# A change to a kernel

A Trainium2 kernel in raw Bass. Each change is traced through the code before it is run; then its result is given, and at the end why.

## The inputs

From the reference program:

~~~python
D_MODEL = 1024
BATCH = 1
SEQ = 2048
DEPTH = 1
D_MIX = D_MODEL
HG_HEADS = 4
HG_DK = 64
HG_DV = 64
HG_WIDTH = HG_HEADS * HG_DV
HG_CHUNK = 64
POOL_WINDOWS = (2, 4, 8, 16)
POOL_GROUPS = len(POOL_WINDOWS)
POOL_GDIM = 64
POOL_WIDTH = POOL_GROUPS * POOL_GDIM
ATT_HEADS = 8
ATT_KV_HEADS = 2
ATT_HDIM = 64
ATT_WIDTH = ATT_HEADS * ATT_HDIM
WINDOW = 128
ATT_BLOCK = WINDOW
D_FF = 2816
CONV_WIDTH = 3
EPS = 1e-6
IN_COLS = (HG_HEADS * HG_DK, HG_HEADS * HG_DK, HG_WIDTH, HG_WIDTH, POOL_WIDTH,
           ATT_WIDTH, ATT_KV_HEADS * ATT_HDIM, ATT_KV_HEADS * ATT_HDIM)
IN_SPLITS = tuple(int(s) for s in np.cumsum(IN_COLS)[:-1])
D_IN = sum(IN_COLS)
kernel_name = 'hymba_style_hybrid_block'
_drawn_inputs = setup_inputs
def setup_inputs(seed: int = 0) -> dict:
    key = jax.random.key(seed)
    ks = jax.random.split(key, 20)
    def nrm(k, shape, scale):
        return jax.random.normal(k, shape, jnp.float32) * scale
    return {
        'x': nrm(ks[0], (BATCH, SEQ, D_MODEL), 1.0),
        'c': nrm(ks[1], (BATCH, D_MODEL), 1.0),
        'w_ada': nrm(ks[2], (DEPTH, D_MODEL, 6 * D_MODEL), D_MODEL ** -0.5),
        'b_ada': nrm(ks[3], (DEPTH, 6 * D_MODEL), 0.01),
        'g_pre_mix': 1.0 + nrm(ks[4], (DEPTH, D_MODEL), 0.1),
        'g_post_mix': 1.0 + nrm(ks[5], (DEPTH, D_MODEL), 0.1),
        'w_in': nrm(ks[6], (DEPTH, D_MODEL, D_IN), D_MODEL ** -0.5),
        'hg_lb_logits': nrm(ks[7], (DEPTH, HG_HEADS * HG_DK), 1.0),
        'hg_norm': 1.0 + nrm(ks[8], (DEPTH, HG_DV), 0.1),
        'pool_w': nrm(ks[9], (DEPTH, POOL_GROUPS, POOL_GDIM, POOL_GDIM), POOL_GDIM ** -0.5),
        'pool_scale': 1.0 + nrm(ks[10], (DEPTH, POOL_WIDTH), 0.1),
        'attn_sinks': nrm(ks[11], (DEPTH, ATT_HEADS), 1.0),
        'w_out': nrm(ks[12], (DEPTH, D_MIX, D_MODEL), D_MIX ** -0.5),
        'g_pre_ffn': 1.0 + nrm(ks[13], (DEPTH, D_MODEL), 0.1),
        'g_post_ffn': 1.0 + nrm(ks[14], (DEPTH, D_MODEL), 0.1),
        'w_up': nrm(ks[15], (DEPTH, D_MODEL, 2 * D_FF), D_MODEL ** -0.5),
        'conv_w': nrm(ks[16], (DEPTH, CONV_WIDTH, 2 * D_FF), CONV_WIDTH ** -0.5),
        'conv_b': nrm(ks[17], (DEPTH, 2 * D_FF), 0.01),
        'w_down': nrm(ks[18], (DEPTH, D_FF, D_MODEL), D_FF ** -0.5),
    }
def setup_inputs(seed=0):
    import zlib
    import numpy as np
    out = dict(_drawn_inputs(seed))
    spreads = {}
    factors = {'b_ada': 3.644, 'attn_sinks': 8.0, 'conv_b': 8.0}
    for name, (base, spread) in spreads.items():
        noise = np.random.default_rng([zlib.crc32(name.encode()), seed]).standard_normal(out[name].shape)
        drawn = base * np.exp(spread * noise) if base else spread * noise
        out[name] = jnp.asarray(drawn.astype(out[name].dtype))
    for name, factor in factors.items():
        out[name] = (out[name] * factor).astype(out[name].dtype)
    return out
~~~

## The kernel

This version passes the check below. Parts that the changes do not touch are left out, as marked.

~~~python
import concourse.bass as bass
from concourse import mybir
from contextlib import ExitStack
P = 128
D = 1024
S = 2048
BT = 512
NB = S // BT
TT = BT // P
KD = D // P
DIN = 2048
FF = 2816
NFF = FF // P
FH = (8, 8, 6)
J0 = (0, 8, 16)
HH, HD = 4, 64
CH = 64
NC = BT // CH
AH, AD = 8, 64
# ... lines 20 to 22 left out
LEVELS = (32, 16, 8, 4, 2, 1)
E_ = 16 + BT
UK = 8
RING = 4
# ... lines 27 to 42 left out
ADA_AFTER = {0: 4, 2: 5, 3: 6, 5: 7, 7: 8, 8: 9, 9: 10, 10: 11}
ADA_SLOT = ((0, 1), (2, 3), (4, 5), (6, 7), (0, 1), (2, 3), (8, 0), (1, 3), (8, 0), (1, 3), (0, 8), (1, 7))
ADA_BANK = 3
FILL_BANK = 7
FILL = {0: (13, 4, 8), 1: (14, 0, 2), 2: (14, 2, 5), 3: (14, 5, 8), 4: (15, 0, 2), 5: (15, 2, 4), 6: (15, 4, 6), 7: (15, 6, 8)}
# ... lines 48 to 54 stand in the diff
            ks, pair = kts[u % 4], kts[u % 4] + kts[u % 4 ^ 1]
            return False, (min(ks) - min(pair)) * 512, len(ks) * 512
    return True, (u % 2) * P, P
class Steps:
    def __init__(self, eng, sem, base=0):
# ... lines 60 to 64 left out
def hymba_block(nc, x, c, w_ada, b_ada, g_pre_mix, g_post_mix, w_in, hg_norm, pool_w, pool_scale,
# ... lines 66 to 79 left out
    split_w = nc.dram_tensor("split_w", [UNITS, P, 2, UK * P], fp32, kind="Internal").ap()
    ctx = ExitStack()
    with ctx:
        def sb(name, shape, dt=fp32, at=ctx):
            return at.enter_context(nc.sbuf_tensor(name, shape, dt))
# ... lines 85 to 91 left out
        xts = ExitStack()
        ATT = sb("ATT", [P, TT, 2, AH // 2, P], f32r, xts)
        xts.close()
# ... lines 95 to 97 left out
        ident = sb("ident", [P, P])
        ones = sb("ones", [P, P])
        hgmask = sb("hgmask", [P, len(LEVELS), P // 2])
# ... lines 101 to 103 left out
        VT = sb("VT", [P, 91])
        CW = sb("CW", [P, 4, 2 * NFF])
        MOD = sb("MOD", [P, 48])
        AB = sb("AB", [P, 2, 2, KD])
        GC = sb("GC", [P, 2, KD])
# ... lines 109 to 121 stand in the diff
        oh = sb("oh", [P, 2, TT])
        ss = sb("ss", [P, 4, TT])
        rs = sb("rs", [P, 4, TT])
        halo = sb("halo", [P, 2 * NFF, 2])
        KT = sb("KT", [P, 2, WIN + BT])
# ... lines 127 to 133 left out
        nrm = ExitStack()
        XN = sb("XN", [P, TT, D], fp32, nrm)
        nrm.close()
        mix = ExitStack()
        def mb(name, shape, dt=fp32):
            return sb(name, shape, dt, mix)
        GT = mb("GT", [P, TT, 256])
        KDT = mb("KDT", [P, TT, 256])
        O = mb("O", [P, TT, 256])
        R = mb("R", [P, 2, BT])
        fst = ExitStack()
        F = sb("F", [P, 2, BT], fp32, fst)
        fst.close()
        PV = mb("PV", [P, 2, 16 + BT])
# ... lines 148 to 154 stand in the diff
        QE = mb("QE", [P, 2, BT])
        AQ = mb("AQ", [P, AH // 2, BT])
        early = ExitStack()
        UT = sb("UT", [P, 3, BT], fp32, early)
        KG = sb("KG", [P, 2, BT], fp32, early)
        ZB = sb("ZB", [P, 2, 2 * BT], fp32, early)
        wide = ExitStack()
        AWZ = sb("AWZ", [P, 4, 512], fp32, wide)
        wide.close()
        ZR = sb("ZR", [P, 2, 2 * TT, P // 2], fp32, early)
        early.close()
        late = ExitStack()
        SM = sb("SM", [P, 3, 4, 2 * WIN], fp32, late)
        PT = sb("PT", [P, 2, 2, 4, P], fp32, late)
        late.close()
        res = ExitStack()
        XR = sb("XR", [P, TT, D], fp32, res)
        res.close()
        mix.close()
        ffn = ExitStack()
# ... lines 175 to 183 left out
        ffn.close()
        pre = ExitStack()
# ... lines 186 to 188 left out
        sb("B_A_place", [P, 2 * BT + TT * HH * P], fp32, pre)
# ... lines 190 to 192 left out
        AWT = sb("AWT", [P, 4, 512], fp32, pre)
        pre.close()
        gk = ExitStack()
        AWG = sb("AWG", [P, 4, 512], fp32, gk)
# ... lines 197 to 203 stand in the diff
        ada_bank = lambda e: e if e < ADA_PRE else ADA_BANK
        unit_bank = lambda u, first: FILL_BANK if u >= 12 else u % ADA_BANK if first else u % RING
        ps = ctx.enter_context(nc.psum_tensor("ps", [P, 8, 512], fp32))
# ... lines 207 to 213 stand in the diff
        s = {n: sem(n) for n in names}
        def split_place(u):
            chan, start, n = place(u)
            q = (u // 2) % 2
# ... lines 218 to 223 left out
        def _(sp):
            def rows(dst, p0, src, n):
                sp.dma_start(stage[p0:p0 + n, dst, :], src.rearrange("l (r q) -> (l r) q", q=P)).then_inc(s["params"], 16)
# ... lines 227 to 235 left out
            def load(slot, src, kt):
                sp.dma_start(raw[:, slot, 0:kt, :], src).then_inc(s[f"raw{slot}"], 16)
# ... lines 238 to 253 left out
            sp.dma_start(sink[:], attn_sinks.to_broadcast([P, AH])).then_inc(s["params2"], 16)
# ... lines 255 to 263 left out
            def keep(u, row=None):
                n = 2 * UK * P if width(u) == UK * P else width(u)
                dst = split_w[u if row is None else row]
                src = wt[:, u % RING, :, :, :].rearrange("p a k n -> p a (k n)").bitcast(fp32)
                if n == 2 * UK * P:
                    sp.dma_start(dst, src).then_inc(s[f"kept{u % RING}"], 16)
                else:
                    sp.dma_start(dst[:, :, 0:n], src[:, :, 0:n]).then_inc(s[f"kept{u % RING}"], 16)
            def rows_of(u, i=None):
                src = split_w[u:u + 1] if i is None else split_w[ds(i * 4 + u, 1)]
                return src.rearrange("u p a n -> p (u a) n")
# ... lines 275 to 289 left out
            def first_block():
# ... lines 291 to 323 left out
                sp.wait_ge(s["qe_ready"], 1)
# ... lines 325 to 328 left out
                for f in range(3):
                    for i in range(FH[f] // 2):
                        for v in range(2):
                            col = i * 256 + J0[f] * P + v * FF
                            load_pair(i * 2 + OFF_UP[f] // 2 + v, w_up_d[:, :, col:col + 256])
# ... lines 334 to 374 left out
        def _(pool):
            step = Steps(pool, s["pool_steps"])
            step(pool.memset(ones[:], 1.0))
            step(pool.memset(ident[:], 0.0))
            step(pool.affine_select(out=ident[:], in_=ident[:], compare_op=ALU.not_equal, fill=1.0, base=0,
# ... lines 380 to 384 left out
            step(pool.memset(hgmask[:], 0.0))
            for l, w in enumerate(LEVELS):
                v = hgmask[:, l, :].rearrange("p (n w) -> p n w", w=w)
                n = P // (2 * w)
                step(pool.memset(v, 1.0))
                step(pool.affine_select(out=v, in_=v, compare_op=ALU.is_ge, fill=0.0, base=0,
# ... lines 391 to 396 stand in the diff
                                    pattern=[[0, 4], [1, 2 * WIN]], channel_multiplier=-1))
            step(pool.affine_select(out=bands, in_=bands, compare_op=ALU.is_ge, fill=NEG, base=WIN,
                                    pattern=[[0, 4], [-1, 2 * WIN]], channel_multiplier=1))
            step(pool.memset(bmask[:, 1, :, 0:WIN], NEG))
            step(pool.memset(identb[:], 0.0))
            step(pool.affine_select(out=identb[:], in_=identb[:], compare_op=ALU.not_equal, fill=1.0, base=0,
# ... lines 403 to 411 stand in the diff
                step(pool.memset(nwcol[sl, i // 2:i // 2 + 1], float(-w)))
                step(pool.memset(invw[sl, i // 2:i // 2 + 1], 1.0 / w))
            step(pool.iota(corr[:], pattern=[[0, 2], [1, 16]], base=1, channel_multiplier=0,
                           allow_small_or_imprecise_dtypes=True))
            step(pool.memset(halo[:], 0.0))
# ... lines 417 to 421 left out
            def low(base, u):
                src, hi, lo = split_place(u)
                pool.wait_ge(s["w_hi"], base + (u + 1))
                pool.tensor_tensor(lo, src, hi.bitcast(fp32), ALU.subtract).then_inc(s["w_lo"], 1)
# ... lines 426 to 438 left out
        def _(pe):
            mm, tr = nc.tensor.matmul, nc.tensor.transpose
            def fenced(sem_, value):
                pe.wait_ge(sem_, value)
                pe.sem_inc(s["pe_fence"], 1)
            pe.wait_ge(s["ident_ready"], 1)
            pe.wait_ge(s["params"], 16 * 9)
            tr(ps[:, 1, 0:91], stage[0:91, 0, :], ident[0:91, 0:91]).then_inc(s["stage_tr"], 1)
            def ada_rows(e):
                for h in range(2):
                    slot, use = ada_use(e, h)
                    pe.wait_ge(s[f"ada{slot}"], 16 * use)
                    for j in range(4):
                        ins = mm(ps[32 * j:32 * j + 32, ada_bank(e), :], CA[:, 4 * h + j, :], AW[slot][:, j, :],
                                 start=(h == 0), stop=(h == 1))
                ins.then_inc(s["ada_mm"], 1)
            def ada_columns(e):
                pe.wait_ge(s["ada_taken"], e + 1)
                bank = ada_bank(e)
                for n in range(4):
                    ins = mm(ps[:, bank, n:n + 1], RB(e)[:, n * P:n * P + P], sel[:], start=True, stop=True)
                ins.then_inc(s["ada_col"], 1)
            def prep_tiles(k):
                for t in range(TT):
                    ins = tr(ps[:, 4 + k % 4, t * P:t * P + P], XN[:, t, k * P:k * P + P], ident[:])
# ... lines 464 to 476 left out
            for k in range(4, KD):
                pe.wait_ge(s["t32_ready"], k - 3)
                prep_tiles(k)
                if k == 4:
                    pe.wait_ge(s["params2"], 16 * 6)
                    pe.wait_ge(s["ab_ready"], 1)
                    for i in (1, 2):
                        tr(ps[:, i, 256:344], stage[0:88, i, :], ident[0:88, 0:88]).then_inc(s["stage_tr"], 1)
            def gate_rows(i):
                pe.wait_ge(s["dg_ready"], i + 1)
                mm(ps[:, G_BANKS[i], :], ones[:], DG[:, 4 * i:4 * i + 4, :].rearrange("p a n -> p (a n)"),
                   start=True, stop=True).then_inc(s["g_mm"], 1)
            def one_block(b, first):
# ... lines 490 to 496 left out
                def k_tile(slot, k, bank):
                    w = wh[:, slot, k, :]
                    mm(ps[:, bank, :], w, hTh[:, k, :], start=(k == 0), stop=False)
                    mm(ps[:, bank, :], w, hTl[:, k, :], start=False, stop=False)
                    ins = mm(ps[:, bank, :], wl[:, slot, k, :], hTh[:, k, :], start=False, stop=(k == KD - 1))
# ... lines 502 to 509 left out
                def product_tm(u, n, ks, ph, parts, first, last, bank_free=None):
                    flat = lambda w, j: w[:, u % RING, :, :].rearrange("p k n -> p (k n)")[:, j * 512:j * 512 + 512]
                    for t in range(TT):
                        if bank_free:
                            pe.wait_ge(s[bank_free[0]], bank_free[1] + t)
                        for j, k in enumerate(ks):
                            h, l = parts(k, t)
                            f, e = first and j == 0, last and j == len(ks) - 1
                            mm(ps[:, 4 * n + t, :], h, flat(wh, j), start=f, stop=False)
                            mm(ps[:, 4 * n + t, :], l, flat(wh, j), start=False, stop=False)
                            ins = mm(ps[:, 4 * n + t, :], h, flat(wl, j), start=False, stop=e)
# ... lines 521 to 523 left out
                def k_tiles(u, k0, k1, halfway=None):
                    if k0 == 0:
# ... lines 526 to 528 left out
                        elif u == 12:
                            pe.wait_ge(s["level_taken"], b * 13 + 11)
# ... lines 531 to 548 left out
                def transposed(k, bank, tiles):
                    for t in tiles:
                        ins = tr(ps[:, bank, t * P:t * P + P], XN[:, t, k * P:k * P + P], ident[:])
                    return ins
                def token_major(xs, src, level=0):
                    if level:
                        pe.wait_ge(s["level_taken"], b * 13 + (2 * level + 1))
                    for x_, f in zip(xs, src):
                        pe.wait_ge(s["tok_taken"], b * 7 + (x_ - 1)) if x_ > 1 else None
                        for i in range(4):
                            ins = tr(ps[:, 6 + x_ % 2, i * P:i * P + P], f(i), ident[:])
                        ins.then_inc(s["tok_tr"], 1)
# ... lines 561 to 586 stand in the diff
                    pe.wait_ge(s["ab_ready"], 1)
                    pe.wait_ge(s["stage_taken"], 3)
                def scores(x_):
                    t, hh = x_ % 4, x_ // 4
                    if x_ >= 2:
                        pe.wait_ge(s["es_ready"], b * 8 + (x_ - 1))
                    kind = bmask[:, 1 if t == 0 else 0, :, :].rearrange("p h n -> p (h n)")
                    for par in range(2):
                        mm(ps[:, 2 * (x_ % 2) + par, :], identb[:], kind, start=True, stop=False)
                    for j in range(2):
                        for par in range(2):
                            r = slice(64 * par, 64 * par + 64)
                            ins = mm(ps[:, 2 * (x_ % 2) + par, j * 256:j * 256 + 256], AQ[r, 2 * hh + j, t * P:t * P + P],
                                     KT[r, hh, t * P:t * P + 256], start=False, stop=(j == 1))
                    ins.then_inc(s["s_mm"], 1)
                def chunk_states():
                    fenced(s["level_taken"], b * 13 + 9)
                    for n in range(NC):
                        r = slice(64 * (n % 2), 64 * (n % 2) + 64)
                        for h in range(HH):
                            col = (n // 2) * P + (h // 2) * 64
                            ins = mm(ps[64 * (h % 2):64 * (h % 2) + 64, 4 + n % 2, col:col + 64],
                                     KDT[r, n // 2, h * 64:h * 64 + 64], VH[r, n // 2, h * 64:h * 64 + 64],
                                     start=True, stop=True)
                    ins.then_inc(s["dstate_mm"], 1)
# ... lines 612 to 645 left out
                pe.wait_ge(s["state_ready"], b * 8 + 8)
# ... lines 647 to 651 left out
                def pooling():
                    fenced(s["pool_ready"], b + 1)
                    for a in range(2):
                        for q in range(2):
                            r = slice(64 * q, 64 * q + 64)
                            ins = mm(ps[r, 6 + a, :], PW[r, a, r], R[r, a, :], start=True, stop=True)
                    ins.then_inc(s["pool_mm"], 1)
                def recurrence():
                    place = lambda t, h: (4 + h % 2, slice(t * P + (h // 2) * 64, t * P + (h // 2) * 64 + 64))
# ... lines 661 to 669 stand in the diff
                            r = slice(64 * (h % 2), 64 * (h % 2) + 64)
                            for par in range(2):
                                cidx = 2 * t + par
                                ins = mm(ps[64 * par:64 * par + 64, bank, cols],
                                         QE[r, h // 2, cidx * CH:cidx * CH + CH], SS[r, cidx, h // 2, :],
                                         start=False, stop=(t == TT - 1 and h >= 2))
                    ins.then_inc(s["hgo_mm"], 1)
                def transposed_probs(x_):
# ... lines 678 to 680 left out
                    else:
                        pe.wait_ge(s["hgo_taken"], b * 2 + 2)
                    for g in range(2):
                        for n in range(4):
                            ins = tr(ps[:, 4 + g, n * P:n * P + P],
                                     SM[:, x_ % 3, n, g * P:g * P + P], ident[:])
                        ins.then_inc(s["p_tr"], 1)
                def weighted_values(x_):
# ... lines 689 to 691 left out
                    for g in range(2):
                        pe.wait_ge(s["p_copied"], b * 16 + (2 * x_ + g + 1))
                        for par in range(2):
                            ins = mm(ps[64 * par:64 * par + 64, 6, 0:256], VA[:, t + g, hh * 64:hh * 64 + 64],
                                     PT[:, x_ % 2, g, 2 * par:2 * par + 2, :].rearrange("p n q -> p (n q)"),
                                     start=(g == 0), stop=(g == 1))
                    ins.then_inc(s["pv_mm"], 1)
                fenced(s["level_taken"], b * 13 + 13)
# ... lines 700 to 720 left out
                def last_out_units():
                    flat = lambda w, v, j: w[:, (OFF_OUT + v) % RING, :, :].rearrange("p k n -> p (k n)")[:, j * 512:j * 512 + 512]
                    for t in range(TT):
                        for v in (6, 7):
                            if t == 0:
                                weights(OFF_OUT + v)
                            for j, k in enumerate(OUT_K[v % 4]):
                                h, l = mixed(k, t)
                                mm(ps[:, 4 + t, :], h, flat(wh, v, j), start=False, stop=False)
                                mm(ps[:, 4 + t, :], l, flat(wh, v, j), start=False, stop=False)
                                ins = mm(ps[:, 4 + t, :], h, flat(wl, v, j), start=False, stop=(v == 7 and j == 1))
# ... lines 732 to 736 left out
                pe.wait_ge(s["o_ready"], b + 1)
                for a in range(2):
                    for t in range(TT):
                        ins = tr(ps[:, 4 + a, t * P:t * P + P], O[:, t, a * P:a * P + P], ident[:])
                    ins.then_inc(s["hgt_tr"], 1)
# ... lines 742 to 772 left out
                for f in range(3):
                    with pe.Fori(0, FH[f] // 2) as i:
                        def bank(u):
# ... lines 776 to 821 left out
        def _(act):
            act.preload_act_table_set("natural_log_exp_and_others")
            def high(u):
                src, hi, _ = split_place(u)
                act.activation(hi, src, ACT.Copy).then_inc(s["w_hi"], 1)
# ... lines 827 to 864 left out
            def one_block(b, first):
# ... lines 866 to 900 left out
                def prep(z, k):
                    act.wait_ge(s["prep_tr"], b * 16 + (8 if z else 16) + k + 1)
                    bank = k if z else 4 + k % 4
# ... lines 904 to 917 left out
                act.activation(T1[:], T1[:], ACT.Ln, bias=ones[:, 0:1]).then_inc(s["softplus"], 1)
# ... lines 919 to 932 left out
                act.activation(QE[:], QE[:], ACT.Ln, bias=ones[:, 0:1]).then_inc(s["q_softplus"], 1)
# ... lines 934 to 948 left out
                def token_tile(x_, dst):
                    act.wait_ge(s["tok_tr"], b * 7 + x_ + 1)
                    act.activation(dst, ps[:, 6 + x_ % 2, :], ACT.Copy).then_inc(s["tok_taken"], 1)
# ... lines 952 to 1004 left out
                act.wait_ge(s["tok_taken"], b * 7 + 7)
# ... lines 1006 to 1008 left out
                act.activation(flatT2, flatT2, ACT.Ln, bias=ones[:, 0:1]).then_inc(s["g_softplus"], 1)
# ... lines 1010 to 1013 left out
                act.wait_ge(s["g_sub"], b + 1)
                act.activation(T2[:], T2[:], ACT.Exp).then_inc(s["g_exp"], 1)
# ... lines 1016 to 1019 left out
                act.wait_ge(s["hgo_mm"], b + 1)
                for g in range(2):
                    act.activation(T1[:].rearrange("p a n -> p (a n)")
                                   .rearrange("p (t j par n) -> p par t j n", t=TT, par=2, n=HD)[:, g],
                                   ps[:, 4 + g, :].rearrange("p (t j n) -> p t j n", t=TT, n=HD), ACT.Square)\
                       .then_inc(s["o_squared"], 1)
                act.wait_ge(s["out_stored"], b * 64 + 64)
                for x_ in range(8):
# ... lines 1028 to 1040 left out
                    if x_ == 2:
                        act.wait_ge(s["oss_ready"], b + 1)
                        step(act.activation(oss[:, 1, :], oss[:, 0, :], ACT.Ln, scale=1.0 / HD, bias=eps[:]))
                        act.activation(oss[:, 1, :], oss[:, 1, :], ACT.Exp, scale=-0.5).then_inc(s["or_ready"], 1)
# ... lines 1045 to 1048 left out
                for a in range(2):
                    act.wait_ge(s["hgt_tr"], b * 2 + a + 1)
# ... lines 1051 to 1053 left out
                act.wait_ge(s["pool_mm"], b + 1)
# ... lines 1055 to 1155 left out
        def _(dve):
            V = nc.vector
            tt, ts, stt = V.tensor_tensor, V.tensor_scalar, V.scalar_tensor_tensor
            pre_ = Steps(dve, s["dve_up"])
            def fenced(sem_, value):
                dve.wait_ge(sem_, value)
                dve.sem_inc(s["dve_fence"], 1)
# ... lines 1163 to 1170 left out
            tt(CA[:], cact[:].unsqueeze(2).to_broadcast([P, KD, 32]), VT[:, 82:90].unsqueeze(2).to_broadcast([P, KD, 32]),
               ALU.mult).then_inc(s["cact_ready"], 1)
            dve.wait_ge(s["next_r"], 1)
            for t in range(TT):
                ts(XN[:, t, :], XN[:, t, :], rs[:, 0, t:t + 1], None, ALU.mult).then_inc(s["xn_ready"], 1)
            def low_first(u):
                src, hi, lo = split_place(u)
                dve.wait_ge(s["w_hi"], u + 1)
                tt(lo, src, hi.bitcast(fp32), ALU.subtract).then_inc(s["w_lo"], 1)
            low_first(0)
            low_first(1)
            def scale_and_shift(z):
                sh, sc = (MOD[:, 24 * z + 8 * i:24 * z + 8 * i + 8] for i in range(2))
                pre_(stt(AB[:, z, 0, :], sc, 1.0, VT[:, 48 + 16 * z:56 + 16 * z], ALU.add, ALU.mult))
                return pre_(V.tensor_copy(AB[:, z, 1, :], sh)) if z else V.tensor_copy(AB[:, z, 1, :], sh)
            def diagonals(z):
                pre_(tt(GC[:, z, :], MOD[:, 24 * z + 16:24 * z + 24], VT[:, 56 + 16 * z:64 + 16 * z], ALU.mult))
                for n in range(8):
                    ins = ts(DG[:, 8 * z + n, :], ident[:], GC[:, z, n:n + 1], None, ALU.mult)
# ... lines 1190 to 1194 left out
            pre_(tt(MOD[:, 0:16].rearrange("p (a n) -> p a n", n=4), ps[:, 0:4, 0:4],
                    VT[:, 0:16].rearrange("p (a n) -> p a n", n=4), ALU.add))
            scale_and_shift(0).then_inc(s["ab_ready"], 1)
            def split_first(k):
                dve.wait_ge(s["t32_ready"], k + 1)
                pre_(V.tensor_copy(hTh[:, k, :], T32[:, k % 2, :]))
                tt(hTl[:, k, :], T32[:, k % 2, :], hTh[:, k, :].bitcast(fp32), ALU.subtract).then_inc(s["t32_split"], 1)
# ... lines 1202 to 1212 left out
            pre_(V.tensor_copy(sinks[:].rearrange("p g (par j) -> p g par j", par=2),
                               sink[:].rearrange("p (g j par) -> p g par j", g=2, j=2)))
            pre_(ts(nsinks[:], sinks[:], -1.0, None, ALU.mult))
            for q in range(2):
                r = slice(64 * q, 64 * q + 64)
                pre_(tt(PW[r, :, r], PW32[r], invw[r].unsqueeze(2).to_broadcast([64, 2, 64]), ALU.mult))
            pre_(V.reciprocal(corr[:], corr[:]))
            for a in range(2):
                pre_(ts(corr[:, a, :], corr[:, a, :], wcol[:, a:a + 1], 1.0, ALU.mult, ALU.max))
            def one_block(b, first):
                eb_, tb = b * EVACS, b * 20 + 8
                step = Steps(dve, s["dve_steps"], b * DVE_STEPS)
                def normalise(t):
                    dve.wait_ge(s["prep_r"], b * TT + t + 1)
                    ts(XN[:, t, :], XT[:, t, :], rs[:, 2, t:t + 1], None, ALU.mult).then_inc(s["xn_ready"], 1)
                def split(q, k):
                    dve.wait_ge(s["t32_ready"], tb + (q + 1))
                    step(V.tensor_copy(hTh[:, k, :], T32[:, q % 2, :]))
                    tt(hTl[:, k, :], T32[:, q % 2, :], hTh[:, k, :].bitcast(fp32), ALU.subtract)\
# ... lines 1232 to 1235 left out
                tt(F[:], T2[:], F[:], ALU.subtract).then_inc(s["logk"], 1)
                flat = lambda y: y[:].rearrange("p a n -> p (a n)")
                for a in range(2):
                    V.tensor_tensor_scan(B[:, a, :], cmask[:], T2[:, a, :], 0.0, ALU.mult, ALU.add)\
                        .then_inc(s["b_ready"], 1)
                def chunks(y):
                    return y[:].rearrange("p a (n w) -> p (a n) w", w=CH)
                def level_sub(l):
                    w = LEVELS[l]
                    if l > 1:
                        dve.wait_ge(s["level_taken"], b * 13 + (2 * l - 1))
                    v = flat(B).rearrange("p (n w) -> p n w", w=2 * w)
                    tt(ZB[:, l % 2, :].rearrange("p (n w) -> p n w", w=2 * w), v,
                       v[:, :, w - 1:w].to_broadcast([P, BT // w, 2 * w]), ALU.subtract).then_inc(s["lev_sub"], 1)
                def level_mul(l):
                    w = LEVELS[l]
                    dve.wait_ge(s["lev_exp"], b * 12 + 2 * l + 2)
                    z, q, k = (y.rearrange("p (n w) -> p n w", w=2 * w) for y in (ZB[:, l % 2, :], flat(Q), flat(K)))
                    step(tt(ZR[:, l % 2, :, :].rearrange("p a (n w) -> p (a n) w", w=w),
                            z[:, :, w:2 * w], q[:, :, w:2 * w], ALU.mult))
                    tt(z[:, :, 0:w], z[:, :, 0:w], k[:, :, 0:w], ALU.mult).then_inc(s["z_ready"], 1)
# ... lines 1257 to 1274 stand in the diff
                    dve.wait_ge(s["s_mm"], b * 8 + x_ + 1)
                    step(V.tensor_reduce(st[:, 0, v, :], ps[:, 2 * k:2 * k + 2, :].rearrange("p a (h n) -> p (a h) n", h=2),
                                         axis=AX, op=ALU.max))
                    step(stt(st[:, 1, v, :], st[:, 0, v, :], -(AD ** -0.5), nsinks[:, hh, :], ALU.mult, ALU.min))
                    tt(st[:, 2, v, :], sinks[:, hh, :], st[:, 1, v, :], ALU.add).then_inc(s["row_max"], 1)
                def normalised(x_):
# ... lines 1281 to 1283 left out
                    step(tt(st[:, 5, v, :], st[:, 3, v, :], st[:, 4, v, :], ALU.add))
                    step(V.reciprocal(st[:, 5, v, :], st[:, 5, v, :]))
                    for n in range(4):
                        ts(SM[:, v, n, :], SM[:, v, n, :], st[:, 5, v, n:n + 1], None, ALU.mult).then_inc(s["p_norm"], 1)
                def att_low(x_):
                    t, hh = x_ % 4, x_ // 4
                    dve.wait_ge(s["att_hi"], b * 8 + x_ + 1)
                    tt(ATT[:, t, 1, 2 * hh:2 * hh + 2, :], ps[:, 6, 0:256].rearrange("p (j q) -> p j q", j=2),
                       ATT[:, t, 0, 2 * hh:2 * hh + 2, :].bitcast(fp32), ALU.subtract).then_inc(s["att_lo"], 1)
                def window_sums(a):
                    dve.wait_ge(s["acc_taken"], eb_ + 15 + a)
                    step(ts(PV[:, a, 0:16], PVc[:, a, :], 1.0, None, ALU.mult))
                    cur, nxt = (y[:].rearrange("p a n -> p (a n)")[:, 0:E_] for y in (Q, K))
                    x_ = PV[:, a, :]
                    step(tt(cur[:, 1:], x_[:, 1:], x_[:, 0:E_ - 1], ALU.add))
                    for n, w in enumerate((2, 4, 8)[:3 if a else 1]):
                        r = slice(64, 128) if n == 2 * a else slice(0, 128)
                        step(tt(nxt[r, 2 * w - 1:], cur[r, 2 * w - 1:], cur[r, w - 1:E_ - w], ALU.add))
                        cur, nxt = nxt, cur
                    for r, y in ((slice(0, 64), nxt), (slice(64, 128), cur)):
                        step(tt(y[r, 16:32], y[r, 16:32], corr[r, a, :], ALU.mult))
                        ins = stt(R[r, a, :], PV[r, a, 16:], nwcol[r, a:a + 1], y[r, 16:], ALU.mult, ALU.add)
                        if a and r.start:
                            ins.then_inc(s["pool_ready"], 1)
# ... lines 1308 to 1311 left out
                tt(chunks(T2), chunks(B)[:, :, CH - 1:CH].to_broadcast([P, 2 * NC, CH]), chunks(B), ALU.subtract)\
# ... lines 1313 to 1317 left out
                stt(flat(Q), flat(Q), HD ** -0.5, flat(QE), ALU.mult, ALU.mult).then_inc(s["q_ready"], 1)
# ... lines 1319 to 1321 left out
                tt(R[:], Q[:], K[:], ALU.mult).then_inc(s["qk_ready"], 1)
                dve.wait_ge(s["bexp"], b + 1)
                tt(QE[:], Q[:], T1[:], ALU.mult).then_inc(s["qe_ready"], 1)
                dve.wait_ge(s["kdexp"], b + 1)
                tt(KG[:], K[:], T2[:], ALU.mult).then_inc(s["kd_ready"], 1)
# ... lines 1327 to 1333 left out
                for n in range(NC):
                    dve.wait_ge(s["dstate_mm"], b + 1)
                    for a in range(2):
                        ins = stt(SS[:, n + 1, a, :], SS[:, n, a, :], EB[:, a, n:n + 1],
                                  ps[:, 4 + n % 2, (n // 2) * P + a * 64:(n // 2) * P + a * 64 + 64], ALU.mult, ALU.add)
                        if a:
                            ins.then_inc(s["state_ready"], 1)
                            dve.wait_ge(s["state_ready"], b * 8 + n + 1)
                        else:
                            step(ins)
                dve.wait_ge(s["g_softplus"], b + 1)
                flatGT = GT[:].rearrange("p t n -> p (t n)")
                stt(flat(T2), flatGT, 0.0, flat(T2), ALU.min, ALU.subtract).then_inc(s["g_sub"], 1)
# ... lines 1347 to 1351 left out
                dve.wait_ge(s["g_exp"], b + 1)
                step(tt(flatGT, flatGT, flat(T2), ALU.mult))
                pairs = lambda y: y.rearrange("p t (j par n) -> p par t j n", par=2, n=HD)
                for g in range(2):
                    dve.wait_ge(s["o_squared"], b * 2 + g + 1)
                    tt(pairs(O[:])[:, g], ps[:, 4 + g, :].rearrange("p (t j n) -> p t j n", t=TT, n=HD), pairs(GT[:])[:, g],
                       ALU.mult).then_inc(s["hgo_taken"], 1)
                T1o = flat(T1).rearrange("p (h n) -> p h n", n=HD)
                for x_ in range(8):
# ... lines 1361 to 1366 left out
                    if x_ == 1:
                        V.tensor_reduce(oss[:, 0, :], T1o, axis=AX, op=ALU.add).then_inc(s["oss_ready"], 1)
                    if first and x_ == 2:
                        dve.wait_ge(s["oss_ready"], 1)
# ... lines 1371 to 1375 left out
                    if x_ == 3:
                        dve.wait_ge(s["or_ready"], b + 1)
                        dve.wait_ge(s["hgo_taken"], b * 2 + 2)
                        tt(heads(O[:]), heads(O[:]), oss[:, 1, :].unsqueeze(2).to_broadcast([P, 16, HD]), ALU.mult)\
                            .then_inc(s["o_ready"], 1)
# ... lines 1381 to 1401 left out
                for t in range(TT):
                    dve.wait_ge(s["half_ready"], b * (2 * TT + 1) + t + 1)
                    tt(XN[:, t, 0:512], ps[:, t, :], G[:, 0, 0:512], ALU.mult).then_inc(s["premul"], 1)
                dve.wait_ge(s["x_loaded"], b * 16 + 16)
                def post_mix(t):
# ... lines 1407 to 1410 left out
                    stt(XT[:, t, :], XN[:, t, :], rs[:, 1, t:t + 1], XR[:, t, :], ALU.mult, ALU.add).then_inc(s["fin_done"], 1)
# ... lines 1412 to 1418 left out
                for f in range(3):
                    with dve.Fori(0, FH[f] // 2) as i:
# ... lines 1421 to 1423 left out
                        def conv(u):
                            col = i * 2 + (J0[f] + (u % 2) + NFF * (u // 2))
# ... lines 1426 to 1435 left out
                        def gated(u):
                            dve.wait_ge(s["gelu_done"], jb + (u + 1))
                            dve.wait_ge(s["conv_done"], m + (4 + 2 + u + 1))
                            tt(P32[:, u, :], cv[:, u, :], cv[:, 2 + u, :], ALU.mult).then_inc(s["prod_ready"], 1)
# ... lines 1440 to 1457 left out
                    for n in range(2 if f else 0):
                        for t in range(TT):
# ... lines 1460 to 1465 left out
                            tt(y, y, ps[:, 4 * n + t, :], ALU.add).then_inc(s["y_added"], 1)
                        if f == 1 and n == 0:
                            dve.wait_ge(s["next_r"], b + 2)
                            for t in range(TT):
                                ts(XN[:, t, :], XN[:, t, :], rs[:, 0, t:t + 1], None, ALU.mult).then_inc(s["xn_ready"], 1)
                for t in range(TT):
                    dve.wait_ge(s["fin_r"], b * 2 * TT + TT + t + 1)
                    step(stt(XN[:, t, :], Y[:, t, :], rs[:, 3, t:t + 1], G[:, 1, :], ALU.mult, ALU.mult))
                    tt(XT[:, t, :], XT[:, t, :], XN[:, t, :], ALU.add).then_inc(s["fin_done"], 1)
# ... lines 1475 to 1495 left out
~~~

## The check

Each version is built for the chip and then run in the instruction-level simulator with its race detector on. The run must end, and the outputs must be finite and agree with the reference within bounds. A version can fail by a data race, a semaphore race, a deadlock, NaN or inf, wrong values, a read of memory that it has not written, or a refusal by the build. The simulator fills memory that was never written with NaN and refuses most reads of bytes that still belong to an earlier tile. The race detector takes semaphore waits and drains, with what follows from them, as order. Queue order serves between TensorE's matmuls and transposes, except in the row-tile case below; on another engine it does not order a compute instruction's write after an earlier compute instruction's read, whatever the distance. It also counts as data races, when nothing orders them, two engines on one PSUM bank and 32-partition quadrant, reads included; two matmuls from different row tiles of one tiling mode into one bank and quadrant; and two Pool instructions in which different Q7 cores both read or both write the same 16 partitions, the cores being counted from each operand's start partition. A wait on an engine's compute instruction covers its earlier compute instructions. Most reads of SBUF or PSUM bytes last written under another tensor's name are refused, padding included.

## Change 1, to the kernel above

~~~diff
--- before.py
+++ after.py
@@ -48,7 +48,7 @@
 def ada_use(e, h):
     slot = ADA_SLOT[e][h]
     return slot, sum(s == slot for p in ADA_SLOT[:e] for s in p) + 1
-ACT_STEPS, DVE_STEPS, UP_STEPS = 28, 97, 16
+ACT_STEPS, DVE_STEPS, UP_STEPS = 28, 98, 16
 def place(u):
     for off, kts in ((OFF_OUT, OUT_K),) + tuple(zip(OFF_DN, DN_K)):
         if off <= u < off + 8:
@@ -109,13 +109,13 @@
         cact = sb("cact", [P, KD])
         CA = sb("CA", [P, KD, 32])
         sel = sb("sel", [P, 1])
+        eye = sb("eye", [P, CH])
         eps = sb("eps", [P, 1])
         sink = sb("sink", [P, AH])
         sinks = sb("sinks", [P, 2, 4])
         nsinks = sb("nsinks", [P, 2, 4])
         PW = sb("PW", [P, 2, P])
         invw = sb("invw", [P, 2])
-        hsel = sb("hsel", [P, 2])
         wcol = sb("wcol", [P, 2])
         nwcol = sb("nwcol", [P, 2])
         corr = sb("corr", [P, 2, 16])
@@ -148,7 +148,11 @@
         Q = mb("Q", [P, 2, BT])
         K = mb("K", [P, 2, BT])
         B = mb("B", [P, 2, BT])
-        A = mb("A", [P, TT, HH, P])
+        wide_a = ExitStack()
+        AWA = sb("AWA", [P, 4, 512], fp32, wide_a)
+        wide_a.close()
+        A = mb("A", [P, TT, HH, CH])
+        mb("A_rest", [P, 1024])
         VH = mb("VH", [P, TT, 256])
         T1 = mb("T1", [P, 2, BT])
         T2 = mb("T2", [P, 2, BT])
@@ -197,7 +201,7 @@
         gk.close()
         quarter = lambda y: y.rearrange("p (k n) -> p k n", n=512)
         AW = (quarter(XT[:, 0:2, :].rearrange("p t d -> p (t d)")), quarter(XT[:, 2:4, :].rearrange("p t d -> p (t d)")),
-              quarter(A[:].rearrange("p t h n -> p (t h n)")), AQ[:], quarter(ZB[:].rearrange("p a n -> p (a n)")),
+              AWA[:], AQ[:], quarter(ZB[:].rearrange("p a n -> p (a n)")),
               AWZ[:], AWQK[:], AWT[:], AWG[:])
         DG = AWT[:].rearrange("p k (a n) -> p (k a) n", n=P)
         RB = lambda e: G[:, e % 4 // 2, (e % 2) * 512:(e % 2) * 512 + 512]
@@ -207,7 +211,7 @@
         names = """ada0 ada1 ada2 ada3 ada4 ada5 ada6 ada7 ada8 ada_taken ada_col ident_ready params2 mod_read ab_ready next_loaded next_sq next_r raw0 raw1 w_hi w_lo unit_done ada_mm params const_ready stage_tr stage_taken cact_ready dg_ready
           g_mm g_taken x_loaded out_stored prep_r xn_ready prep_tr t32_ready t32_split acc_taken softplus logk k_ready qk_ready
           b_ready q_softplus q_sub q_exp q_ready bexp qe_ready kdd kdexp kd_ready lev_sub lev_exp z_ready level_mm level_taken
-          tok_tr tok_taken dstate_mm state_ready pool_ready pool_mm hgo_mm hgo_taken oss_ready or_ready g_softplus g_sub g_exp o_squared o_ready hgt_tr
+          tok_tr tok_taken dstate_mm state_ready pool_ready pool_mm intra_mm hgo_mm hgo_taken oss_ready or_ready g_softplus g_sub g_exp o_squared o_ready hgt_tr
           k_copied att_hi att_lo p_norm s_mm row_max probs es_ready p_tr p_copied pv_mm tile_done half_ready premul fin_r fin_done conv_done gelu_done
           prod_ready ph_ready p_ready y_added act_steps dve_steps dve_up act_ada pool_steps pe_fence dve_fence
           kept0 kept1 kept2 kept3 pair0 pair1 pair2 pair3""".split()
@@ -391,6 +395,9 @@
                                         pattern=[[-2 * w, n], [0, w]], channel_multiplier=1))
                 step(pool.affine_select(out=v, in_=v, compare_op=ALU.is_ge, fill=0.0, base=w - 1,
                                         pattern=[[2 * w, n], [0, w]], channel_multiplier=-1))
+            step(pool.tensor_copy(hgmask[64:128, :, 0:32], hgmask[64:128, :, 32:64]))
+            for q in range(2):
+                step(pool.tensor_copy(eye[64 * q:64 * q + 64, :], ident[64 * q:64 * q + 64, 64 * q:64 * q + 64]))
             bands = bmask[:].rearrange("p a h n -> p (a h) n")
             step(pool.memset(bmask[:], 0.0))
             step(pool.affine_select(out=bands, in_=bands, compare_op=ALU.is_ge, fill=NEG, base=-1,
@@ -403,9 +410,6 @@
                                     pattern=[[-1, P]], channel_multiplier=1))
             step(pool.memset(cmask[:], 1.0))
             step(pool.memset(cmask[:].rearrange("p (n w) -> p n w", w=CH)[:, :, 0:1], 0.0))
-            for par in range(2):
-                for q in range(2):
-                    step(pool.memset(hsel[64 * par:64 * par + 64, q:q + 1], float(par == q)))
             for i, w in enumerate((2, 4, 8, 16)):
                 sl = slice(64 * (i % 2), 64 * (i % 2) + 64)
                 step(pool.memset(wcol[sl, i // 2:i // 2 + 1], float(w)))
@@ -561,26 +565,30 @@
                 def two_tiles(buf, a0, g):
                     return lambda i: buf[:, a0 + i % 2, (2 * g + i // 2) * P:(2 * g + i // 2) * P + P]
                 def level(o, tok):
-                    if o:
-                        pe.wait_ge(s["z_ready"], b * 6 + o)
-                    else:
-                        pe.wait_ge(s["qk_ready"], b + 1)
                     if o >= 2:
                         pe.wait_ge(s["level_taken"], b * 13 + (2 * o - 3))
                     if tok and o % 2:
                         pe.wait_ge(s["tok_taken"], b * 7 + tok)
+                    if o:
+                        fenced(s["z_ready"], b * 6 + o)
+                    else:
+                        fenced(s["qk_ready"], b + 1)
                     for t in range(TT):
                         for j in range(2):
-                            if o:
-                                col = (2 * t + j) * 64
+                            for c in range(2):
                                 for par in range(2):
                                     r = slice(64 * par, 64 * par + 64)
-                                    ins = mm(ps[:, 4 + 2 * (o % 2) + par, col:col + 64],
-                                             ZB[r, (o - 1) % 2, j * BT + t * P:j * BT + t * P + P],
-                                             ZR[r, (o - 1) % 2, j * TT + t, :], start=True, stop=True)
-                            else:
-                                col = 4 * t + 2 * j
-                                ins = mm(ps[:, 4, col:col + 2], R[:, j, t * P:t * P + P], hsel[:], start=True, stop=True)
+                                    to = slice(64 * c, 64 * c + 64)
+                                    tok0 = t * P + 64 * c
+                                    if o:
+                                        col = (2 * t + j) * 32
+                                        ins = mm(ps[to, 4 + 2 * (o % 2) + par, col:col + 32],
+                                                 ZB[r, (o - 1) % 2, j * BT + tok0:j * BT + tok0 + 64],
+                                                 ZR[r, (o - 1) % 2, j * TT + t, 32 * c:32 * c + 32], start=True, stop=True)
+                                    else:
+                                        col = 2 * t + j
+                                        ins = mm(ps[to, 4 + par, col:col + 1], R[r, j, tok0:tok0 + 64], ones[r, 0:1],
+                                                 start=True, stop=True)
                     ins.then_inc(s["level_mm"], 1)
                 if first:
                     pe.wait_ge(s["const_ready"], 1)
@@ -661,9 +669,14 @@
                     for t in range(TT):
                         for h in range(HH):
                             bank, cols = place(t, h)
-                            mm(ps[:, bank, cols], A[:, t, h, :], VH[:, t, h * 64:h * 64 + 64],
-                               start=(t == 0 and h < 2), stop=False)
-                    fenced(s["qe_ready"], b + 1)
+                            for c in range(2):
+                                r = slice(64 * c, 64 * c + 64)
+                                ins = mm(ps[r, bank, cols], A[r, t, h, :], VH[r, t, h * 64:h * 64 + 64],
+                                         start=(t == 0 and h < 2), stop=False)
+                                if t == TT - 1 and h == HH - 1:
+                                    ins.then_inc(s["intra_mm"], 1)
+                    pe.wait_ge(s["qe_ready"], b + 1)
+                    fenced(s["intra_mm"], b * 2 + 2)
                     for t in range(TT):
                         for h in range(HH):
                             bank, cols = place(t, h)
@@ -1257,18 +1270,24 @@
                 def level_take(o):
                     if o == 0:
                         dve.wait_ge(s["level_mm"], b * 7 + 1)
-                        tt(A[:].rearrange("p t h n -> p (t h) n"), ident[:].unsqueeze(1).to_broadcast([P, 16, P]),
-                           ps[:, 4, 0:16].unsqueeze(2).to_broadcast([P, 16, P]), ALU.mult).then_inc(s["level_taken"], 1)
+                        heads_a = A[:].rearrange("p t h n -> p (t h) n").rearrange("p (a par) n -> p par a n", par=2)
+                        for g in range(2):
+                            ins = tt(heads_a[:, g], eye[:].unsqueeze(1).to_broadcast([P, 8, CH]),
+                                     ps[:, 4 + g, 0:8].unsqueeze(2).to_broadcast([P, 8, CH]), ALU.mult)
+                            if g:
+                                ins.then_inc(s["level_taken"], 1)
+                            else:
+                                step(ins)
                         return
                     w = LEVELS[o - 1]
                     fenced(s["level_taken"], b * 13 + (2 * o - 1))
                     fenced(s["level_mm"], b * 7 + o + 1)
                     for g in range(2):
-                        src = ps[:, 4 + 2 * (o % 2) + g, :].rearrange("p (a n w) -> p a n w", a=8, w=w)
+                        src = ps[:, 4 + 2 * (o % 2) + g, 0:256].rearrange("p (a n w) -> p a n w", a=8, w=w)
                         dst = A[:].rearrange("p t h n -> p (t h) n").rearrange("p (a par) (n w) -> p par a n w", par=2, w=2 * w)\
                             [:, g, :, :, w:2 * w]
-                        m = hgmask[:, o - 1, :].rearrange("p (n w) -> p n w", w=w)\
-                            .unsqueeze(1).to_broadcast([P, 8, 64 // w, w])
+                        m = hgmask[:, o - 1, 0:32].rearrange("p (n w) -> p n w", w=w)\
+                            .unsqueeze(1).to_broadcast([P, 8, 32 // w, w])
                         V.copy_predicated(dst, m.bitcast(i32), src).then_inc(s["level_taken"], 1)
                 def row_max(x_):
                     hh, v, k = x_ // 4, x_ % 3, x_ % 2
~~~

### Trace

1. Hunks, in order.
   - `DVE_STEPS` goes 97→98.
   - `eye` [P,64] is added and `hsel` removed.
   - `A` shrinks from [P,4,4,128] to [P,4,4,64]. `A_rest` [P,1024] follows it, and `AWA` [P,4,512] overlays both.
   - `AW[2]` becomes `AWA[:]`.
   - Semaphore `intra_mm` is added.
   - Pool: copies columns 32:64 of `hgmask` to 0:32 on partitions 64:128, fills `eye`, and drops the `hsel` memsets.
   - PE `level`: waits reordered and fenced. Matmuls become 64×64 tiles on banks 4..7; level 0 uses banks 4 and 5.
   - PE `recurrence`: the intra matmuls split by 64-row chunk, then wait on `intra_mm`.
   - DVE `level_take`: two ops at level 0, and 32-column sources and masks afterwards.

2. `DVE_STEPS`. In `level_take(0)`, g=0 takes `step(ins)` and g=1 takes `then_inc(s["level_taken"], 1)`. That is one new step per block, 97+1=98. `level_taken` still gains 1 at o=0 and 2 for each of o=1..6, which is 13 per block, so the `b * 13` offsets hold.

3. Space. `A` plus `A_rest` is 1024+1024 words, the old 2048. `B_A_place` spans `2 * BT + TT * HH * P` = 1024+2048 words, still B plus both. `eye` adds 256 bytes and `hsel` gives back 8. Growth is small and the total cannot be formed from the printed lines.

4. Could `A` be read as bytes last written under the name `AWA`? The first access to `A` in a block is the level 0 `tt`. Its two halves cover par 0 and 1, all eight `a` and all 64 columns, so every byte is rewritten as `A`. The later `copy_predicated` and the matmuls touch only those bytes, and nothing printed reads `A_rest`. `AWA` takes the same DMA writes and PE reads as slot 2 did. Its last users are in entry 5 of `ADA_SLOT`, and `ADA_AFTER` places that at unit 2, well before level 0.

5. Pool constants. After the loop, row p≥64 of `hgmask` at width w is set where p−2wn lies in 0..w−1, with n counting the whole 128-token tile. For p=64, w=32 the only block is n=1, columns 32:64, and the copy moves it to 0:32. For p=70, w=4, block n=8 sits at columns 32..35 and lands at local n=0. Rows below 64 already use 0:32. Source and destination columns are disjoint. `eye[64q+i, n] = ident[64q+i, 64q+n]` is a 64×64 identity on each half. Operands starting at partition 64 put other Q7 cores on those partitions than full-height instructions do, but every instruction is wrapped in `step`, whose body is left out. The same wrapper encloses the existing `nwcol` half-partition memsets between full-height ones. DVE uses `corr`, filled later on the Pool stream, before `one_block`. The exact wait line is left out.

6. Level 0 on PE. For t, j, c, par the output is `ps[64c.., 4+par, 2t+j]`, the sum over the 64 rows of head 2j+par of `R` for tokens t·128+64c onward. First trip: bank 4, column 0, partitions 0:64. Last (t=3, j=1, c=1, par=1): bank 5, column 7, partitions 64:128. DVE takes `ps[:, 4 + g, 0:8]` with a=2t+j and par=g, matching `(a par)` of `A`. Each op has one PSUM input, and all operands start at partition 0.

7. Is bank 5 free at level 0, where formerly only bank 4 was used? Prep transposes fill `4 + k % 4`, so bank 5 at k=1 and 5. `qk_ready` needs Q and K, which come from products over all `hTh` tiles. Each `hTh` tile follows `t32_ready`, ACT's evacuation of that bank. The chain serves bank 5 exactly as bank 4; in later blocks DVE's reads of the down products there come before its `qk_ready`. `G_BANKS` is left out and is not guessed at. Level 2, next on banks 4 and 5, waits `level_taken` ≥ 1, posted by g=1 after g=0's step.

8. Do two row tiles meet in one bank and quadrant within the levels? The row tile is `par` and the bank is `4 + 2 * (o % 2) + par` (level 0: `4 + par`), so a bank sees one row tile whichever `c` is written. `chunk_states` uses row n%2 and bank 4+n%2, the same pairing. No conflict there.

9. Level contents. `ZR` holds 64 upper-half queries per 128 tokens; slice `32c:32c+32` is chunk c's share, since every 2w ≤ 64 divides a chunk. `ZB` from `tok0` gives that chunk's 64 keys. Columns run (2t+j)·32, from 0 to 224+32=256, and DVE reads exactly `0:256`. At w=32, src, dst and mask are [P,8,1,32]; at w=4, [P,8,8,4]; at w=1, [P,8,32,1]. All agree. Every start=True matmul clears bits only, and none of these accumulates.

10. Moved waits in `level`. All former conditions remain: `z_ready` or `qk_ready`, the `level_taken` reuse and `tok_taken`. Only their order changes. Can order alone block? For o ≥ 3, DVE reaches `z_ready` for o through `level_taken` ≥ 2l−1 with l=o−1, the same 2o−3 PE waits on; at o=2 PE's `level_taken` ≥ 1 comes from `level_take(0)`, which waits for level 0's `level_mm`, so no cycle is added. `fenced` also raises `pe_fence`, which no printed line waits on.

11. Recurrence, intra part. Row tile c writes only partitions 64c..64c+63, so in either bank the two row tiles stay in different quadrants. At t=0, h=0, start clears bank 4's bits, each c its own two quadrants; h=1 does so for bank 5. At h=2, columns 64:128 have clear bits and are overwritten, in the same row tile and hence in queue order. `A[r, t, h, :]` is keys by queries, so output rows 64c.. are that chunk's queries. Cross-chunk products were zero before, since the largest level spans 64.

12. Intra to inter. Inter matmuls use row tile h%2 on bank 4+h%2, both output halves. Bank 4, partitions 64:128 was written by row tile 1 and now takes row tile 0: a conflict if unordered. Two increments of `intra_mm` fire per block (t=3, h=3, c=0 and 1), and `fenced(s["intra_mm"], b * 2 + 2)` needs both: 2 at b=0, 8 at b=3. The Trainium skill's TensorE page states that matmuls complete in program order, so the last one covers the earlier ones in both banks. Both increments come from PE, so the wait cannot be met by others.

13. Level 6 to intra. Bank 4, partitions 64:128 passes from row tile 0 to row tile 1. `fenced(s["level_taken"], b * 13 + 13)` stands between, and DVE posts that after `level_mm`. The state reads of banks 4 and 5 are closed by the `state_ready` wait at b·8+8.

14. WAR on `R`: `window_sums` rewrites it on DVE, which has already waited for `level_mm` ≥ b·7+1. WAR on `A` in the next block: DVE took `hgo_taken` after `o_squared`, which follows `hgo_mm`.

15. Weighing. No fault was found. The riskiest new access is the inter matmuls' change of row tile in banks 4 and 5, closed by the `intra_mm` fence. Next is level 0's earlier use of bank 5, closed in the first block by the `t32_ready` chain and in later blocks by the wait on `qk_ready`, which DVE posts after its reads of that bank, with `G_BANKS` unseen. The forecast is that this version will pass.

Verdict before the run: it passes the check (chance of passing: 86 in 100).

### Result

The version passed the check.

## Why change 1 passed

A near version failed with a data race:

~~~text
PsumBankConflict: PSUM bank conflict (core 0): PE WRITE(ps) and the earlier PE WRITE(ps) both use PSUM bank 4, partitions 64-95, and nothing orders them: the earlier instruction is PE instruction #817 and engine PE is only synchronized with PE instructions through #763. PSUM collision: two Tensor Engine matmuls from different row tiles (stationary operands at SBUF partitions 64 and 0, tiling mode 64x64) write the same PSUM bank quadrant (partitions 64-127 and 64-127) without ordering. The PE array runs different row tiles of one tiling mode concurrently; on trn2 this is NRT error 1004 (PSUM_COLLISION) at 4 or more fp32 columns per matmul and silently wrong sums at 1-2 columns.
[cut]
~~~

From that version to this one:

~~~diff
--- before.py
+++ after.py
@@ -212,5 +212,5 @@
           g_mm g_taken x_loaded out_stored prep_r xn_ready prep_tr t32_ready t32_split acc_taken softplus logk k_ready qk_ready
           b_ready q_softplus q_sub q_exp q_ready bexp qe_ready kdd kdexp kd_ready lev_sub lev_exp z_ready level_mm level_taken
-          tok_tr tok_taken dstate_mm state_ready pool_ready pool_mm hgo_mm hgo_taken oss_ready or_ready g_softplus g_sub g_exp o_squared o_ready hgt_tr
+          tok_tr tok_taken dstate_mm state_ready pool_ready pool_mm intra_mm hgo_mm hgo_taken oss_ready or_ready g_softplus g_sub g_exp o_squared o_ready hgt_tr
           k_copied att_hi att_lo p_norm s_mm row_max probs es_ready p_tr p_copied pv_mm tile_done half_ready premul fin_r fin_done conv_done gelu_done
           prod_ready ph_ready p_ready y_added act_steps dve_steps dve_up act_ada pool_steps pe_fence dve_fence
@@ -672,7 +672,10 @@
                             for c in range(2):
                                 r = slice(64 * c, 64 * c + 64)
-                                mm(ps[r, bank, cols], A[r, t, h, :], VH[r, t, h * 64:h * 64 + 64],
-                                   start=(t == 0 and h < 2), stop=False)
-                    fenced(s["qe_ready"], b + 1)
+                                ins = mm(ps[r, bank, cols], A[r, t, h, :], VH[r, t, h * 64:h * 64 + 64],
+                                         start=(t == 0 and h < 2), stop=False)
+                                if t == TT - 1 and h == HH - 1:
+                                    ins.then_inc(s["intra_mm"], 1)
+                    pe.wait_ge(s["qe_ready"], b + 1)
+                    fenced(s["intra_mm"], b * 2 + 2)
                     for t in range(TT):
                         for h in range(HH):
~~~

The riskiest place is `recurrence`, where the matmuls change row tile inside one bank. The intra matmuls now contract over `A[r, t, h, :]` with `r = slice(64 * c, 64 * c + 64)`, so the row tile is c and partitions 64 to 127 of bank 4 are written by row tile 64. The inter matmuls contract over `QE[r, h // 2, ...]` with `r` taken from `h % 2`. For even h the bank is 4 and the row tile is 0, and par=1 writes partitions 64 to 127 of it.

The checker's rule, stated in its message and in the Trainium skill's PSUM page, is that different row tiles of one tiling mode must not write one bank and quadrant unordered.

`fenced(s["intra_mm"], b * 2 + 2)` supplies the order. The last two intra matmuls of a block each increment `intra_mm`, and both increments are needed.

The near version had only `fenced(s["qe_ready"], b + 1)`, a wait on DVE's progress that says nothing of PE's intra matmuls. Its message names stationary operands at partitions 64 and 0, mode 64x64, bank 4, partitions 64-127 twice, and PE synchronized only through #763. That is likely an intra c=1 matmul against an inter par=1 matmul with even h. Before the change the intra matmuls contracted over all 128 partitions, so there were no 64-row intra tiles.

On a chip. No chip run of this version is shown, and a pass in the simulator leaves that open.

The trace in hindsight. The forecast was right. Step 12 decided it: it named bank 4, partitions 64:128, row tiles 1 and 0, and the line that orders them. Its count holds: two increments per block, 2 at b=0 and 8 at b=3.

Step 5 is false in one example, "For p=70, w=4, block n=8 sits at columns 32..35 and lands at local n=0". The selects keep p−2wn ≥ 0 and w−1+2wn−p ≥ 0, so the step's rule and its w=32 example are right. By that rule 70−64 = 6 is outside 0..3, so row 70 is set in no block at w=4; rows 64 to 67 are the ones set in block n=8. The slip does not touch the copy, which moves that block to columns 0..3 for every row from 64 up.

Step 5 left the `step` body and DVE's wait unseen, and step 7 left `G_BANKS` unseen; the pass settles these for the simulator.

To carry over. When a change splits full-height matmuls into 64-row tiles, compare the row tile of each with that of later matmuls of the same tiling mode into the same PSUM bank and quadrant, and look between them for an explicit drain or a wait that proves the earlier matmuls complete.
